# A change to a kernel

A Trainium2 kernel in Tile. Each change is traced through the code before it is run; then its result is given, and at the end why.

## The reference

~~~python
import math
import jax, jax.numpy as jnp
from jax import lax
import numpy as np
D_MODEL = 1024
BATCH = 1
SEQ = 1024
DEPTH = 1
N_HEADS = 8
HEAD_DIM = 64
V_DIM = 2 * HEAD_DIM
ATTN_QK = N_HEADS * 2 * HEAD_DIM
ATTN_V = N_HEADS * V_DIM
Q_BLOCK = 128
POOL_WINDOWS = (2, 4, 8, 16)
N_POOL_GROUPS = len(POOL_WINDOWS)
POOL_GROUP_IN = 128
POOL_IN = N_POOL_GROUPS * POOL_GROUP_IN
POOL_GROUP_OUT = D_MODEL // N_POOL_GROUPS
N_BRANCHES = 2
IN_COLS = 2 * ATTN_QK + ATTN_V + POOL_IN + N_BRANCHES * D_MODEL
D_FF = -(-8 * D_MODEL // (3 * 256)) * 256
ALPHA = (2 * DEPTH) ** 0.25
BETA = (8 * DEPTH) ** -0.25
LN_EPS = 1e-5
RMS_EPS = 1e-5
N_MOD = 6
kernel_name = "hybrid_diffattn_multipool_deepnorm_block"
def alibi_slopes(n_heads):
    return np.array([2.0 ** (-8.0 * (h + 1) / n_heads) for h in range(n_heads)], dtype=np.float32)
def layer_norm(x, g=None, b=None):
    xf = x.astype(jnp.float32)
    mu = jnp.mean(xf, axis=-1, keepdims=True)
    var = jnp.mean(jnp.square(xf - mu), axis=-1, keepdims=True)
    y = (xf - mu) * lax.rsqrt(var + LN_EPS)
    if g is not None:
        y = y * g.astype(jnp.float32) + b.astype(jnp.float32)
    return y.astype(x.dtype)
def modulate(h, shift, scale):
    return h * (1.0 + scale[:, None, :]) + shift[:, None, :]
def diff_attention(q, k, v, lam, slopes, sub_g, lambda_init):
    B, S = q.shape[0], q.shape[1]
    nb = S // Q_BLOCK
    scale = HEAD_DIM ** -0.5
    kpos = jnp.arange(S)
    qb = q.reshape(B, nb, Q_BLOCK, N_HEADS, 2, HEAD_DIM).transpose(1, 0, 2, 3, 4, 5)
    def block(args):
        qblk, i = args
        qpos = i * Q_BLOCK + jnp.arange(Q_BLOCK)
        dist = jnp.abs(qpos[:, None] - kpos[None, :]).astype(jnp.float32)
        bias = -slopes[:, None, None] * dist[None]
        s = jnp.einsum('bqhmd,bkhmd->bhmqk', qblk, k,
                       preferred_element_type=jnp.float32) * scale + bias[None, :, None]
        p = jax.nn.softmax(s, axis=-1)
        a = p[:, :, 0] - lam * p[:, :, 1]
        return jnp.einsum('bhqk,bkhe->bqhe', a, v.astype(jnp.float32))
    o = lax.map(block, (qb, jnp.arange(nb)))
    o = o.transpose(1, 0, 2, 3, 4).reshape(B, S, N_HEADS, V_DIM)
    o = o * lax.rsqrt(jnp.mean(jnp.square(o), axis=-1, keepdims=True) + RMS_EPS)
    o = o * sub_g.astype(jnp.float32) * (1.0 - lambda_init)
    return o.reshape(B, S, ATTN_V).astype(q.dtype)
def multiscale_pool(u, w_pool, pool_scale):
    B, S = u.shape[0], u.shape[1]
    ug = u.astype(jnp.float32).reshape(B, S, N_POOL_GROUPS, POOL_GROUP_IN)
    csum = jnp.concatenate(
        [jnp.zeros((B, 1, N_POOL_GROUPS, POOL_GROUP_IN), jnp.float32), jnp.cumsum(ug, axis=1)], axis=1)
    t = jnp.arange(S)
    half = jnp.array([w // 2 for w in POOL_WINDOWS])
    lo = jnp.clip(t[:, None] - half[None, :], 0, S)
    hi = jnp.clip(t[:, None] + half[None, :], 0, S)
    g_idx = jnp.arange(N_POOL_GROUPS)[None, :]
    win_sum = csum[:, hi, g_idx] - csum[:, lo, g_idx]
    cnt = (hi - lo).astype(jnp.float32)[None, :, :, None]
    pooled = win_sum / cnt - ug
    y = jnp.einsum('bsgc,gce->bsge', pooled, w_pool.astype(jnp.float32))
    y = y.reshape(B, S, D_MODEL) * pool_scale.astype(jnp.float32)
    return y.astype(u.dtype)
def setup_inputs(seed: int = 0) -> dict:
    key = jax.random.key(seed)
    ks = jax.random.split(key, 20)
    n = jax.random.normal
    f32 = jnp.float32
    L, D = DEPTH, D_MODEL
    return {
        "x": n(ks[0], (BATCH, SEQ, D), f32),
        "c": n(ks[1], (BATCH, D), f32),
        "w_ada": n(ks[2], (L, D, N_MOD * D), f32) * (0.5 * D ** -0.5),
        "b_ada": n(ks[3], (L, N_MOD * D), f32) * 0.01,
        "w_in": n(ks[4], (L, D, IN_COLS), f32) * D ** -0.5,
        "lambda_q1": n(ks[5], (L, HEAD_DIM), f32) * 0.1,
        "lambda_k1": n(ks[6], (L, HEAD_DIM), f32) * 0.1,
        "lambda_q2": n(ks[7], (L, HEAD_DIM), f32) * 0.1,
        "lambda_k2": n(ks[8], (L, HEAD_DIM), f32) * 0.1,
        "sub_g": 1.0 + 0.02 * n(ks[9], (L, V_DIM), f32),
        "w_pool": n(ks[10], (L, N_POOL_GROUPS, POOL_GROUP_IN, POOL_GROUP_OUT), f32) * POOL_GROUP_IN ** -0.5,
        "pool_scale": 1.0 + 0.1 * n(ks[11], (L, D), f32),
        "w_out": n(ks[12], (L, D, D), f32) * (BETA * D ** -0.5),
        "ln1_g": 1.0 + 0.02 * n(ks[13], (L, D), f32),
        "ln1_b": 0.02 * n(ks[14], (L, D), f32),
        "w_ffn_in": n(ks[15], (L, D, 2 * D_FF), f32) * D ** -0.5,
        "w_ffn_out": n(ks[16], (L, D_FF, D), f32) * (BETA * D_FF ** -0.5),
        "ln2_g": 1.0 + 0.02 * n(ks[17], (L, D), f32),
        "ln2_b": 0.02 * n(ks[18], (L, D), f32),
    }
def reference(x, c, w_ada, b_ada, w_in, lambda_q1, lambda_k1, lambda_q2, lambda_k2, sub_g,
              w_pool, pool_scale, w_out, ln1_g, ln1_b, w_ffn_in, w_ffn_out, ln2_g, ln2_b):
    B, S, D = x.shape
    slopes = jnp.asarray(alibi_slopes(N_HEADS))
    c_act = jax.nn.silu(c)
    for l in range(DEPTH):
        lambda_init = 0.8 - 0.6 * math.exp(-0.3 * l)
        mod = c_act @ w_ada[l] + b_ada[l]
        sh1, sc1, g1, sh2, sc2, g2 = jnp.split(mod, N_MOD, axis=-1)
        h = modulate(layer_norm(x), sh1, sc1)
        proj = h @ w_in[l]
        q, k, v, u, gates = jnp.split(
            proj, np.cumsum([ATTN_QK, ATTN_QK, ATTN_V, POOL_IN]).tolist(), axis=-1)
        q = q.reshape(B, S, N_HEADS, 2, HEAD_DIM)
        k = k.reshape(B, S, N_HEADS, 2, HEAD_DIM)
        v = v.reshape(B, S, N_HEADS, V_DIM)
        lam = (jnp.exp(jnp.sum(lambda_q1[l].astype(jnp.float32) * lambda_k1[l].astype(jnp.float32)))
               - jnp.exp(jnp.sum(lambda_q2[l].astype(jnp.float32) * lambda_k2[l].astype(jnp.float32)))
               + lambda_init)
        a_out = diff_attention(q, k, v, lam, slopes, sub_g[l], lambda_init)
        p_out = multiscale_pool(u, w_pool[l], pool_scale[l])
        ga, gp = jnp.split(gates, N_BRANCHES, axis=-1)
        mixed = jax.nn.sigmoid(ga) * a_out + jax.nn.sigmoid(gp) * p_out
        y = mixed @ w_out[l]
        x = layer_norm(ALPHA * x + g1[:, None, :] * y, ln1_g[l], ln1_b[l])
        h = modulate(layer_norm(x), sh2, sc2)
        gt, up = jnp.split(h @ w_ffn_in[l], 2, axis=-1)
        y = (jax.nn.silu(gt) * up) @ w_ffn_out[l]
        x = layer_norm(ALPHA * x + g2[:, None, :] * y, ln2_g[l], ln2_b[l])
    return x
_first_inputs = setup_inputs
def setup_inputs(seed=0):
    import zlib
    import numpy as np
    out = dict(_first_inputs(seed))
    spreads = {}
    factors = {'b_ada': 8.0,
     'lambda_q1': 200.0,
     'lambda_k1': 8.0,
     'lambda_q2': 8.0,
     'lambda_k2': 8.0,
     'sub_g': 46.866,
     'pool_scale': 24.286,
     'ln1_g': 21.752,
     'ln1_b': 21.79,
     'ln2_g': 24.916,
     'ln2_b': 24.381,
     'w_ffn_in': 4.001,
     'w_ffn_out': 3.888}
    for name, (base, spread) in spreads.items():
        noise = np.random.default_rng([zlib.crc32(name.encode()), seed]).standard_normal(out[name].shape)
        drawn = base * np.exp(spread * noise) if base else spread * noise
        out[name] = __import__('jax').numpy.asarray(drawn.astype(out[name].dtype))
    for name, factor in factors.items():
        out[name] = (out[name] * factor).astype(out[name].dtype)
    return out
_drawn_inputs = setup_inputs
def setup_inputs(seed=0):
    import zlib
    import numpy as np
    out = dict(_drawn_inputs(seed))
    spreads = {}
    factors = {'sub_g': 2.883, 'ln1_b': 2.696, 'ln2_g': 2.98, 'ln2_b': 2.963}
    for name, (base, spread) in spreads.items():
        noise = np.random.default_rng([zlib.crc32(name.encode()), seed]).standard_normal(out[name].shape)
        drawn = base * np.exp(spread * noise) if base else spread * noise
        out[name] = __import__('jax').numpy.asarray(drawn.astype(out[name].dtype))
    for name, factor in factors.items():
        out[name] = (out[name] * factor).astype(out[name].dtype)
    return out
~~~

## The kernel

This version passes the check below. Parts that the changes do not touch are left out, as marked.

~~~python
import math
from contextlib import ExitStack
import concourse.bass as bass
import concourse.tile as tile
from concourse import mybir
from concourse.masks import make_identity
from concourse._compat import with_exitstack
F32 = mybir.dt.float32
F32R = mybir.dt.float32r
F16 = mybir.dt.float16
I32 = mybir.dt.int32
AF = mybir.ActivationFunctionType
# ... lines 13 to 15 left out
P = 128
S = 1024
D = 1024
KT = D // P
NH = 8
DH = 64
DFF = 2816
NF = DFF // P
HF = 512
ALPHA = 2.0 ** 0.25
EPS = 1e-5
# ... lines 27 to 36 left out
):
# ... lines 38 to 46 left out
    small = ctx.enter_context(tc.tile_pool(name="small", bufs=3))
    big = ctx.enter_context(tc.tile_pool(name="big", bufs=1, reuse_waits="tile"))
    wp = ctx.enter_context(tc.tile_pool(name="wp", bufs=2, reuse_waits="tile"))
    pp = ctx.enter_context(tc.tile_pool(name="pp", bufs=1, space=PSUM))
    dram = ctx.enter_context(tc.tile_pool(name="dram", bufs=1, space=DRAM))
    def ps_s(nm):
        return pp.tile([P, 1024], F32, tag="s", bufs=2, name=nm)
    def ps_g(nm):
        return pp.tile([P, HF], F32, tag="x", bufs=4, name=nm)
    def ps_tr(nm):
        return pp.tile([P, 4, P], F32, tag="x", bufs=4, name=nm)
# ... lines 58 to 60 left out
    x1D = dram.tile([S, D], F32, tag="x1D", name="x1D")
# ... lines 62 to 76 left out
    def rsqrt(y, v, n, nm):
        nc.gpsimd.tensor_tensor(y, v, mhalf[:, 0:n], op=ALU.pow)
    def split(hi, lo, src, eng=None):
        nc.scalar.copy(hi, src)
        (eng or nc.vector).tensor_tensor(lo, src, hi.bitcast(F32), op=ALU.subtract)
# ... lines 82 to 85 left out
    def load_raw(src, nm):
        raw = wp.tile([P, KT, P], F32, tag="raw", bufs=3, name=nm)
        nc.sync.dma_start(raw, src)
        return raw
    def wprep(src, nm, pool=None, pre="w", bufs=2, eng=None):
        raw = load_raw(src, nm + "_r")
# ... lines 92 to 98 left out
    hT_h = big.tile([P, KT, S], F32R, tag="A", name="hT_h")
    hT_l = big.tile([P, KT, S], F32R, tag="B", name="hT_l")
# ... lines 101 to 108 left out
    def ln_stats(src, mv, nm):
        st = small.tile([P, 2, 6], F32, tag="bst", name=nm)
        for i in range(2):
            nc.vector.bn_stats(st[:, i, :], src[:, i * HF:(i + 1) * HF])
        nc.vector.bn_aggr(mv, st)
# ... lines 114 to 116 left out
        nc.gpsimd.tensor_scalar(v, mv, EPS, None, op0=ALU.add)
        rsqrt(y, v, n, nm)
        return y
    def norm(dst, src, nm):
        m = small.tile([P, 2], F32, tag="nmv", name=nm + "mv")
        ln_stats(src, m, nm + "st")
        r = rstd_of(m[:, 1:2], 1, nm + "rs")
        nc.vector.tensor_scalar(dst, src, m[:, 0:1], r, op0=ALU.subtract, op1=ALU.mult)
# ... lines 125 to 130 left out
    def finish(t, z, g, b):
        norm_affine(z, g, b, "n1_%d" % t)
        nc.sync.dma_start(x1D[t * P:(t + 1) * P, :], z)
    acc_tiles = {}
    def ada_step(j, k, pool):
        raw = wp.tile([P, D], F32, tag="raw", bufs=3, name="ada_%d_%d" % (j, k))
# ... lines 137 to 168 left out
    with tc.tile_pool(name="pre", bufs=1, reuse_waits="tile") as pre:
# ... lines 170 to 176 left out
        def ada_load(g):
            for nm, c0 in (("sc", D), ("sh", 0)):
                raw = pre.tile([P, KT, 256], F32, tag="x", bufs=6, name="r%s%d" % (nm, g))
# ... lines 180 to 196 left out
        mv = [pre.tile([P, 2, 2], F32, tag="mv", bufs=4, name="mv%d" % b) for b in range(4)]
        rs = {}
# ... lines 199 to 213 left out
        def ada_gemv(g):
            for nm in ("sc", "sh"):
                accs[nm, g] = pre.tile([P, 256], F32, tag="a" + nm, bufs=2, name="a%s%d" % (nm, g))
            for kk in range(KT):
                for nm in ("sc", "sh"):
                    raw, a = ada[nm, g], accs[nm, g]
# ... lines 220 to 253 left out
        for n, (nm, gg, c0) in enumerate(batch):
# ... lines 255 to 297 left out
    with ExitStack() as ctx2:
        at1 = ctx2.enter_context(tc.tile_pool(name="at1", bufs=1, reuse_waits="tile"))
# ... lines 300 to 311 left out
        def evac_k(h, hf, ps):
            cs = slice(hf * HF, (hf + 1) * HF)
            for m in range(2):
# ... lines 315 to 318 left out
                o = slice((1 - m) * DH, (2 - m) * DH)
                nc.scalar.copy(t[r, cs], ps[r, :])
                nc.vector.tensor_tensor(t[o, cs], ps[r, :], t[r, cs].bitcast(F32), op=ALU.subtract)
        def evac_v(h, hf, ps):
# ... lines 323 to 325 left out
            vT = at1.tile([P, HF], F32, tag="vT", name="vT%d_%d" % (h, hf))
            nc.scalar.copy(vT, ps)
            pt = ps_g("vtr%d_%d" % (h, hf))
            for i in range(4):
                nc.tensor.matmul(pt[:, i * P:(i + 1) * P], vT[:, i * P:(i + 1) * P], ident,
                                 start=True, stop=True, is_transpose=True)
            ks = slice(4 * hf, 4 * hf + 4)
            split(vt[h][0][:, ks, :], vt[h][1][:, ks, :], pt.rearrange("p (a b) -> p a b", b=P))
        pool_on_right = tc.tile_pool(name="pl", bufs=1, side="right", reuse_waits="tile")
        with pool_on_right as pl:
            u, pc = {}, {}
            def u_evac(g, srcs):
# ... lines 338 to 340 left out
                for hf in range(2):
                    nc.scalar.copy(u[g][:, 8 + hf * HF:8 + (hf + 1) * HF], srcs[hf])
            def window(g):
# ... lines 344 to 347 left out
                nc.vector.tensor_tensor(cur[:, lo_:hi_], ug[:, lo_ - 1:hi_ - 1], ug[:, lo_:hi_], op=ALU.add)
                step = 1
                for lev in range(g):
                    nxt = pl.tile([P, S + 16], F32, tag="wb" if lev % 2 == 0 else "wa", name="w%d_%d" % (g, lev))
                    lo_, hi_ = lo_ + step, hi_ - step
                    nc.vector.tensor_tensor(nxt[:, lo_:hi_], cur[:, lo_ - step:hi_ - step],
                                            cur[:, lo_ + step:hi_ + step], op=ALU.add)
# ... lines 355 to 357 left out
                ed = small.tile([P, 16], F32, tag="ed", bufs=2, name="ed%d" % g)
                for n, (t, cnt) in enumerate(edges):
                    nc.vector.scalar_tensor_tensor(ed[:, n:n + 1], cur[:, 8 + t:9 + t], 1.0 / cnt,
                                                   ug[:, 8 + t:9 + t], op0=ALU.mult, op1=ALU.subtract)
                nc.vector.scalar_tensor_tensor(ug[:, 8:8 + S], cur[:, 8:8 + S], 1.0 / (2 * hw), ug[:, 8:8 + S],
                                               op0=ALU.mult, op1=ALU.subtract)
# ... lines 364 to 368 left out
                split(ph, pll, ug[:, 8:8 + S])
                pc[g] = (ph, pll)
            wpl = {}
            def wpool(g):
# ... lines 373 to 376 left out
                split(wh, wl, wr)
                wpl[g] = (wh, wl)
            def pool_mm(g):
                wh, wl = wpl[g]
                ph, pll = pc[g]
                for m in range(2):
                    mi = 2 * g + m
                    for hf in range(2):
                        cs = slice(hf * HF, (hf + 1) * HF)
                        ps = ps_g("pp%d_%d" % (mi, hf))
                        mm3(ps, wh[:, m * P:(m + 1) * P], wl[:, m * P:(m + 1) * P], ph[:, cs], pll[:, cs],
                            True, True)
                        po_ = pl.tile([P, HF], F32, tag="po", bufs=3, name="po%d_%d" % (mi, hf))
# ... lines 390 to 417 left out
        at = ctx2.enter_context(tc.tile_pool(name="at2", bufs=1, reuse_waits="tile"))
# ... lines 419 to 422 left out
        def scores(h, j, zt):
# ... lines 424 to 426 left out
            for m in range(2):
                ps = ps_s("s%d_%d_%d" % (h, j, m))
                q = qd[h, hf, m]
                for kh in range(2):
                    cs = slice(kh * HF, (kh + 1) * HF)
# ... lines 432 to 435 left out
                t = at.tile([P, S], F32, tag="s%d" % m, bufs=2, name="e%d_%d_%d" % (h, j, m))
                nm = small.tile([P, 1], F32, tag="nm", bufs=6, name="nm%d_%d_%d" % (h, j, m))
                o0 = 896 - P * j
                nc.vector.tensor_tensor_reduce(out=t, in0=ps, in1=table[:, o0:o0 + S], scale=-slope,
                                               scalar=3.0e38, op0=ALU.add, op1=ALU.min, accum_out=nm)
                nc.scalar.activation(t, t, AF.Exp, bias=nm, scale=-1.0, accum_out=zt[:, m, j:j + 1])
                s.append(t)
            c1 = small.tile([P, 1], F32, tag="c1", bufs=4, name="c1_%d_%d" % (h, j))
            nc.vector.reciprocal(c1, zt[:, 1, j:j + 1])
            nc.vector.tensor_scalar(c1, c1, nlam, zt[:, 0, j:j + 1], op0=ALU.mult, op1=ALU.mult)
            nc.vector.scalar_tensor_tensor(s[1], s[1], c1, s[0], op0=ALU.mult, op1=ALU.add)
            return s[1]
        def transposes(h, j, a, aT):
            js = slice((j % 2) * P, (j % 2 + 1) * P)
            for q in range(2):
                pt = ps_tr("at%d_%d_%d" % (h, j, q))
                for i in range(4):
                    kt = 4 * q + i
                    nc.tensor.matmul(pt[:, i, :], a[:, kt * P:(kt + 1) * P], ident,
                                     start=True, stop=True, is_transpose=True)
                split(aT[0][:, 4 * q:4 * q + 4, js], aT[1][:, 4 * q:4 * q + 4, js], pt)
        def av(h, g, aT, o_sb, sq):
            ps = ps_av("av%d_%d" % (h, g))
# ... lines 459 to 462 left out
            gs = slice((g % 2) * 256, (g % 2 + 1) * 256)
            nc.scalar.copy(o_sb[:, gs], ps[:, 0:256])
            nc.scalar.activation(sq[:, gs], ps[:, 0:256], AF.Square, scale=OSH)
        def rms(h, hf, sq, zt):
            ps = ps_av("ms%d_%d" % (h, hf))
# ... lines 468 to 470 left out
            nm = "rm%d_%d" % (h, hf)
            ms = small.tile([P, 4], F32, tag="ms", name=nm + "s")
            nc.scalar.copy(ms, ps[:, 0:4])
            zz = small.tile([P, 4], F32, tag="zz", name=nm + "z")
            v = small.tile([P, 4], F32, tag="zv", name=nm + "v")
            mk = small.tile([P, 4], F32, tag="zm", name=nm + "m")
            f = small.tile([P, 4], F32, tag="zf", name=nm + "f")
            z0 = zt[:, 0, 4 * hf:4 * hf + 4]
            eng = nc.gpsimd
            eng.tensor_tensor(zz, z0, z0, op=ALU.mult)
            eng.tensor_scalar(v, zz, EPS * OSH * OSH * P, None, op0=ALU.mult)
            eng.tensor_tensor(v, ms, v, op=ALU.add)
            eng.tensor_scalar(v, v, 1.0 / P, 3.0e38, op0=ALU.mult, op1=ALU.min)
            eng.tensor_scalar(zz, zz, 2.0 ** 40, None, op0=ALU.mult)
            eng.tensor_tensor(mk, zz, ms, op=ALU.subtract)
            eng.tensor_scalar(mk, mk, 0.0, None, op0=ALU.is_gt)
            rsqrt(f, v, 4, nm)
            eng.tensor_tensor(f, f, mk, op=ALU.mult)
            return f
        def mix(h, hf, o_sb, f):
            cs = slice(hf * HF, (hf + 1) * HF)
            nm = "mx%d_%d" % (h, hf)
            pt = at.tile([P, HF], F32, tag="pt", bufs=1, name=nm + "p")
            nc.sync.dma_start(pt, poolD[h * P:(h + 1) * P, cs])
            ps = ps_g(nm + "f")
            bcast_cols(ps, f, 4)
            nc.vector.scalar_tensor_tensor(o_sb, o_sb, subc, ps, op0=ALU.mult, op1=ALU.mult)
            nc.vector.scalar_tensor_tensor(o_sb, gate["a", h][:, cs], 1.0, o_sb, op0=ALU.add, op1=ALU.mult)
            nc.vector.scalar_tensor_tensor(pt, gate["p", h][:, cs], 1.0, pt, op0=ALU.add, op1=ALU.mult)
            nc.vector.tensor_tensor(o_sb, o_sb, pt, op=ALU.add)
# ... lines 501 to 505 left out
            if h == NH - 1 and hf == 0:
                ypart["mh"] = mh
            if h == NH - 1 and hf == 1:
                ypart["mh1"] = mh
            split(mh[:, 0, :], mh[:, 1, :], o_sb)
# ... lines 511 to 516 left out
        def run(key, hf, ev):
            if key[1] < NH:
                ev(key[1], hf, proj(wts[key], hf, "p%s%d_%d" % (key + (hf,))))
        ev_a = lambda hh, hf, ps: evac_gate("a", hh, hf, ps)
        ev_p = lambda hh, hf, ps: evac_gate("p", hh, hf, ps)
        ypart = {}
        def wo_scale(k):
            if k == 0:
                ypart["g1r"] = at.tile([P, D], F32, tag="acc", name="g1r")
                bcast_row(ypart["g1r"], 2)
            ks = slice(k * P, (k + 1) * P)
            raw = wp.tile([P, D], F32, tag="raw", bufs=3, name="wos%d" % k)
            nc.sync.dma_start(raw, wo[ks, :])
            nc.gpsimd.tensor_tensor(raw, raw, ypart["g1r"], op=ALU.mult)
            nc.sync.dma_start(woD[ks, :], raw)
        def wo_prep(k):
            if k == 0:
                ypart["w"] = (big.tile([P, KT, D], F32R, tag="A", name="wo_h"),
                              big.tile([P, KT, D], F32R, tag="B", name="wo_l"))
            raw = wp.tile([P, D], F32, tag="raw", bufs=3, name="wor%d" % k)
            nc.sync.dma_start(raw, woD[k * P:(k + 1) * P, :])
            split(ypart["w"][0][:, k, :], ypart["w"][1][:, k, :], raw)
        def out_load(t, mt):
            ts_ = slice(t * P, (t + 1) * P)
            nk = KT - 1 if t < 6 else KT
            for a in range(2):
                nc.sync.dma_start(mt[a][:, 0:nk, :].bitcast(F32),
                                  mixD[a, 0:nk * P, ts_].rearrange("(k p) s -> p k s", p=P))
        def out_mm(t, mt, ps=None, hfs=(0, 1)):
            ps = ps_s("y%d" % t) if ps is None else ps
            mt = [[m[:, k, :] for k in range(KT)] for m in mt]
            if t < 6:
                for a in range(2):
                    mt[a][KT - 1] = ypart["mh" if t < 4 else "mh1"][:, a, t % 4 * P:(t % 4 + 1) * P]
            for hf in hfs:
                cs = slice(hf * HF, (hf + 1) * HF)
                for k in range(KT):
                    mm3(ps[:, cs], mt[0][k], mt[1][k],
                        ypart["w"][0][:, k, cs], ypart["w"][1][:, k, cs], k == 0, k == KT - 1)
            return ps
        def out_res(t, ps, z, xr=None):
            if xr is None:
                xr = wp.tile([P, D], F32, tag="raw", bufs=3, name="xr%d" % t)
            nc.sync.dma_start(xr, x2[t * P:(t + 1) * P, :])
            nc.vector.scalar_tensor_tensor(z, xr, ALPHA, ps, op0=ALU.mult, op1=ALU.add)
        zs = {}
        def ln_rows():
            t = at.tile([P, 2, D], F32, tag="aTl", name="ln1r")
            nc.sync.dma_start(t[:, 0, :], ln1_g[0:1, :].to_broadcast((P, D)))
            nc.sync.dma_start(t[:, 1, :], ln1_b[0:1, :].to_broadcast((P, D)))
            ypart["ln1"] = (t[:, 0, :], t[:, 1, :])
        mts = {}
        def early_load(t):
            if t == 0 or t == 4:
                mt = [at1.tile([P, KT, P], F32R, tag="kd%d" % a, bufs=2, name="mt%d_%d" % (t, a)) for a in range(2)]
            elif t == 1 or t == 5:
                mt = [at1.tile([P, KT, P], F32R, tag="qd%d" % a, bufs=3, name="mt%d_%d" % (t, a)) for a in range(2)]
            else:
                mt = [at.tile([P, KT, P], F32R, tag="s%d" % a, bufs=2, name="mt%d_%d" % (t, a)) for a in range(2)]
            mts[t] = mt
            out_load(t, mt)
        def early(t):
            ps = out_mm(t, mts[t])
            zs[t] = wp.tile([P, D], F32, tag="whi" if t % 2 == 0 else "wlo", bufs=2, name="z%d" % t)
            out_res(t, ps, zs[t])
# ... lines 582 to 591 left out
        for h in range(NH):
            if h == 0:
                zt = small.tile([P, 2, 8], F32, tag="zt", bufs=2, name="zt0")
# ... lines 595 to 610 left out
            else:
# ... lines 612 to 621 left out
                tail_fill = [lambda: early_load(2), lambda: early_load(3), lambda: early(1),
                             lambda: early_load(4), lambda: early_load(5),
                             lambda: ln_rows(),
                             lambda: rms_mix(h, 1, 0), lambda: finish(0, zs[0], *ypart["ln1"]),
                             lambda: early(2),
                             lambda: rms_mix(h, 1, 1), lambda: finish(1, zs[1], *ypart["ln1"]),
                             lambda: early(3),
                             lambda: finish(2, zs[2], *ypart["ln1"]), lambda: finish(3, zs[3], *ypart["ln1"]),
                             lambda: ypart.update(y4=out_mm(4, mts[4])), lambda: ypart.update(y5=out_mm(5, mts[5]))]
            if h == 0:
                nxt_a = scores(0, 0, zt)
            for j in range(8):
                hf = j // 4
                if j % 4 == 0:
                    o_sb = at.tile([P, HF], F32, tag="o", bufs=2, name="o%d_%d" % (h, hf))
                    sq = at.tile([P, HF], F32, tag="sq", bufs=2, name="sq%d_%d" % (h, hf))
# ... lines 638 to 643 left out
                if j == 7 and not last:
                    zt = small.tile([P, 2, 8], F32, tag="zt", bufs=2, name="zt%d" % n)
# ... lines 646 to 648 left out
                    ada_step(jj, kk, at)
                    if kk == KT - 1:
                        ada_fin(jj)
                elif h >= 4 and j % 2 == 0 and 4 * h + j // 2 < 24:
                    wo_scale(4 * h + j // 2 - 16)
                if pend_av:
                    av(*pend_av.pop())
                if j % 2 == 0:
                    aT = (at.tile([P, KT, 256], F32R, tag="aTh", name="ah%d_%d" % (h, j)),
                          at.tile([P, KT, 256], F32R, tag="aTl", name="al%d_%d" % (h, j)))
                transposes(h, j, cur_a, aT)
                if j % 2 == 1:
                    pend_av.append((h, j // 2, aT, o_sb, sq))
                if last and j == 7:
                    av(*pend_av.pop())
                    for fn in tail_fill:
                        fn()
    hp = ctx.enter_context(ExitStack())
    ffp = hp.enter_context(tc.tile_pool(name="ffp", bufs=1, reuse_waits="tile"))
    h0h = ffp.tile([P, KT, HF], F32R, name="h0h")
    h0l = ffp.tile([P, KT, HF], F32R, name="h0l")
    zxs = ExitStack()
    zxp = zxs.enter_context(tc.tile_pool(name="zx", bufs=1, reuse_waits="tile"))
    zx = zxp.tile([P, 4, D], F32, name="zx")
    evp = hp.enter_context(tc.tile_pool(name="ev", bufs=1, side="right", reuse_waits="tile"))
# ... lines 674 to 704 stand in the diff
    chain = {}
    def prod(ps, w, x, start, stop):
# ... lines 707 to 789 stand in the diff
            r11, r12, r21, r22 = rawg[:, 0:4, :], rawg[:, 4:8, :], rawu[:, 0:4, :], rawu[:, 4:8, :]
            s1, s2 = [evp.tile([P, 4, P], F32, tag="st", bufs=2, name="ws%d_%d" % (f, i)) for i in range(2)]
            s3, s4 = [fi.tile([P, 4, P], F32, tag="st", bufs=2, name="ws%d_%d" % (f, i)) for i in range(2, 4)]
            nc.gpsimd.tensor_tensor(s1, r21, r22, op=ALU.add)
            nc.vector.tensor_tensor(s2, s1, r11, op=ALU.subtract)
            nc.gpsimd.tensor_tensor(s3, r11, r21, op=ALU.subtract)
            nc.vector.tensor_tensor(s4, r12, s2, op=ALU.subtract)
            ops = []
            for i, src in enumerate((s2, s1, s3, s4, r22)):
                o = (fi.tile([P, 4, P], F32R, tag="oh", bufs=7, name="oh%d_%d" % (f, i)),
                     fi.tile([P, 4, P], F32R, tag="ol", bufs=7, name="ol%d_%d" % (f, i)))
                split(*o, src)
                ops.append(o)
            prod(a, ops[0], t2, False, False)
            u2 = ev_tile("u2_%d" % f)
            nc.scalar.copy(u2, a)
            prod(c, ops[1], t1, True, False)
            p5 = ev_tile("p5_%d" % f)
            nc.scalar.copy(p5, c)
            prod(a, ops[2], t3, False, False)
            nc.vector.tensor_tensor(p5, p5, a, op=ALU.add)
            prod(c, ops[3], b22, False, True)
            nc.vector.tensor_tensor(u2, u2, c, op=ALU.add)
            prod(a, ops[4], t4, False, True)
            for half, (g, u) in enumerate(((c11, a), (u2, p5))):
                th = fp.tile([P, HF], F32, tag="th", bufs=4, name="th%d_%d" % (f, half))
                nc.scalar.activation(th, g, AF.Tanh, scale=0.5)
# ... lines 817 to 834 stand in the diff
    mA = big.tile([P, 16, HF], F32, tag="A", name="mA")
    mB = big.tile([P, 16, HF], F32, tag="B", name="mB")
    with tc.tile_pool(name="fo", bufs=1, reuse_waits="tile") as fo:
        m11 = fo.tile([P, NK, HF], F32, name="m11")
        m12, m21 = mA[:, 0:NK, :], mB[:, 0:NK, :]
        opt = lambda tag, nm: fo.tile([P, 2, HF], F32R, tag=tag, bufs=2, name=nm)
        mo = {}
        mo[0] = (opt("moh", "moh0_0"), opt("mol", "mol0_0"))
        e1 = fo.tile([P, 4, HF], F32, name="e1")
        e2 = fo.tile([P, 4, HF], F32, name="e2")
        e3 = fo.tile([P, 4, HF], F32, name="e3")
        t2w = fo.tile([P, NK, HF], F32, name="t2w")
        m22 = fo.tile([P, NK, HF], F32, name="m22")
        tmp = [mA[:, 11:13, :], mA[:, 13:15, :]]
        zb = [mB[:, 11 + 2 * i:13 + 2 * i, :].rearrange("p a b -> p (a b)") for i in range(2)]
        g2r, l2g, l2b, xra, xrb = [m21[:, 2 * i:2 * i + 2, :].rearrange("p a b -> p (a b)") for i in range(5)]
        a = [ps_g("oa%d" % t) for t in range(4)]
        b = []
        for t in range(2):
            s_ = ps_s("ob%d" % t)
            b += [s_[:, 0:HF], s_[:, HF:]]
        def mload(dst, half, k0):
            for p in range(0, NK, 2):
                n = min(2, NK - p)
                nc.sync.dma_start(dst[:, p:p + n, :],
                                  midD[half, k0 + p:k0 + p + n].rearrange("f p c -> p f c"))
        def wblock(i, j, p, n):
            return wfo[(i * NK + p) * P:(i * NK + p + n) * P, j * HF:(j + 1) * HF].rearrange("(f p) c -> p f c", p=P)
        def wload(i, j, p, n, nm):
            r = wp.tile([P, 2, HF], F32, tag="raw", bufs=3, name=nm)
# ... lines 865 to 871 stand in the diff
            if q == 1:
                return m11[:, ps_, :], wload(0, 0, p, n, nm)
            if q == 2:
                return m12[:, ps_, :], wload(1, 0, p, n, nm)
            if q == 6:
                s = tmp[(p // 2) % 2][:, 0:n, :]
                pol(s, m21[:, ps_, :], m22[:, ps_, :], op=ALU.add)
                pol(s, s, m11[:, ps_, :], op=ALU.subtract)
                tw = t2w[:, ps_, :]
                vec(tw, wload(1, 1, p, n, nm + "a"), tw, op=ALU.subtract)
                vec(tw, tw, wload(0, 0, p, n, nm + "b"), op=ALU.add)
                return s, tw
            if q == 5:
                s = tmp[(p // 2) % 2][:, 0:n, :]
                pol(s, m21[:, ps_, :], m22[:, ps_, :], op=ALU.add)
                w = wload(1, 1, p, n, nm)
                vec(w, w, t2w[:, ps_, :], op=ALU.subtract)
                return s, w
            if q == 7:
                s = m11[:, ps_, :]
                pol(s, s, m21[:, ps_, :], op=ALU.subtract)
                w = wload(0, 0, p, n, nm)
                vec(w, t2w[:, ps_, :], w, op=ALU.subtract)
                return s, w
            if q == 3:
                s = m12[:, ps_, :]
                pol(s, s, m22[:, ps_, :], op=ALU.subtract)
                pol(s, s, m11[:, ps_, :], op=ALU.add)
                return s, wload(1, 1, p, n, nm)
            w = wload(1, 0, p, n, nm)
            vec(w, w, t2w[:, ps_, :], op=ALU.subtract)
            return m22[:, ps_, :], w
        def product(q, acc, fresh, close, done, late=0):
            steps = []
            for p in range(0, NK, 2):
                n = min(2, NK - p)
                ms, ws = operand(q, p, n)
                if (q, p) == (1, 0):
                    mh, ml = mo[0]
                else:
                    mh, ml = opt("moh", "moh%d_%d" % (q, p)), opt("mol", "mol%d_%d" % (q, p))
                wh = wp.tile([P, 2, HF], F32R, tag="whi", bufs=2, name="woh%d_%d" % (q, p))
                wl = wp.tile([P, 2, HF], F32R, tag="wlo", bufs=2, name="wol%d_%d" % (q, p))
                split(mh[:, 0:n, :], ml[:, 0:n, :], ms)
                split(wh[:, 0:n, :], wl[:, 0:n, :], ws)
                steps.append((p, n, mh, ml, wh, wl))
                def go(t, st):
                    p, n, mh, ml, wh, wl = st
                    for i in range(n):
                        mm3(acc[t], mh[:, i, t * P:(t + 1) * P], ml[:, i, t * P:(t + 1) * P],
                            wh[:, i, :], wl[:, i, :], fresh and p + i == 0, close and p + i == NK - 1, True)
# ... lines 923 to 927 left out
            for t in range(4):
                for st in steps:
                    go(t, st)
                done(t)
        def out_row(t, tg, c0, c1):
            xr, z = (xra, xrb)[t % 2], zb[t % 2]
            nc.sync.dma_start(xr, x1D[tg * P:(tg + 1) * P, :])
            vec(z[:, HF:], c1, g2r[:, HF:], op=ALU.mult)
            vec(z[:, 0:HF], c0, g2r[:, 0:HF], op=ALU.mult)
            nc.vector.scalar_tensor_tensor(z, xr, ALPHA, z, op0=ALU.mult, op1=ALU.add)
            norm_affine(z, l2g, l2b, "n2_%d" % tg)
            nc.sync.dma_start(out2[tg * P:(tg + 1) * P, :], z)
        product(1, a, True, False, lambda t: nc.scalar.copy(e1[:, t, :], a[t]))
        mload(m12, 0, NK)
        product(2, b, True, True, lambda t: vec(e1[:, t, :], e1[:, t, :], b[t], op=ALU.add))
# ... lines 943 to 947 left out
        product(6, a, False, False, lambda t: nc.scalar.copy(e2[:, t, :], a[t]))
        product(5, b, True, False, lambda t: nc.scalar.copy(e3[:, t, :], b[t]))
        product(7, a, False, False, lambda t: vec(e3[:, t, :], e3[:, t, :], a[t], op=ALU.add))
        g2ps = None
        product(3, b, False, True, lambda t: vec(e2[:, t, :], e2[:, t, :], b[t], op=ALU.add))
        bcast_row2(g2r, 5, b)
        nc.sync.dma_start(l2g, ln2_g[0:1, :].to_broadcast((P, D)))
        nc.sync.dma_start(l2b, ln2_b[0:1, :].to_broadcast((P, D)))
# ... lines 956 to 958 left out
_INS = ['x', 'c', 'w_ada', 'b_ada', 'w_in', 'lambda_q1', 'lambda_k1', 'lambda_q2', 'lambda_k2', 'sub_g',
        'w_pool', 'pool_scale', 'w_out', 'ln1_g', 'ln1_b', 'w_ffn_in', 'w_ffn_out', 'ln2_g', 'ln2_b']
_OUTS = [((1, 1024, 1024), 'float32')]
def kernel(**inputs):
# ... lines 963 to 973 left out
    for i, (shape, dtype) in enumerate(_OUTS):
# ... lines 975 to 981 left out
~~~

## The check

Each version is built for the chip and then run in the instruction-level simulator with its race detector on. The run must end, and the outputs must be finite and agree with the reference within bounds. A version can fail by a data race, a semaphore race, a deadlock, NaN or inf, wrong values, a read of memory that it has not written, or a refusal by the build. The simulator fills memory that was never written with NaN and refuses most reads of bytes that still belong to an earlier tile. Tile gives a tile its slot at its first write; tiles of one tag take their slots in the order in which the code first writes them, while other ready work may be reordered; a deadlock over slots is found when the kernel is built. The race detector takes semaphore waits and drains, with what follows from them, as order. Queue order serves between TensorE's matmuls and transposes, except in the row-tile case below; on another engine it does not order a compute instruction's write after an earlier compute instruction's read, whatever the distance. It also counts as data races, when nothing orders them, two engines on one PSUM bank and 32-partition quadrant, reads included; two matmuls from different row tiles of one tiling mode into one bank and quadrant; and two Pool instructions in which different Q7 cores both read or both write the same 16 partitions, the cores being counted from each operand's start partition. A wait on an engine's compute instruction covers its earlier compute instructions. Most reads of SBUF or PSUM bytes last written under another tensor's name are refused, padding included.

## Change 1, to the kernel above

~~~diff
--- before.py
+++ after.py
@@ -674,31 +674,30 @@
     hrs = ExitStack()
     hrp = hrs.enter_context(tc.tile_pool(name="hr", bufs=1, side="right", reuse_waits="tile"))
     hr = hrp.tile([P, KT, HF], F32, name="hr")
-    def second_mod(pool, x1t, t):
-        nm = "m2_%d" % t
-        js = slice((t % 4) * P, (t % 4 + 1) * P)
-        if t < 4:
-            n2 = x1t
-            dst = pool.tile([P, KT, P], F32, tag="n2", bufs=2, name=nm + "h")
-        else:
-            n2 = pool.tile([P, D], F32, tag="n2", bufs=2, name=nm + "n")
-            dst = hr[:, :, js]
-        norm(n2, x1t, nm)
-        if t < 7:
-            pt = []
-            for q in range(2):
-                p4 = ps_tr(nm + "t%d" % q)
-                pt += [p4[:, i, :] for i in range(4)]
-        else:
-            p8 = ps_s(nm + "t")
-            pt = [p8[:, k * P:(k + 1) * P] for k in range(KT)]
+    def stats_of(src, nm):
+        m = small.tile([P, 2], F32, tag="smv", bufs=8, name=nm + "mv")
+        r = small.tile([P, 1], F32, tag="srs", bufs=8, name=nm + "rs")
+        ln_stats(src, m, nm + "st")
+        nc.gpsimd.tensor_scalar(r, m[:, 1:2], EPS, None, op0=ALU.add)
+        rsqrt(r, r, 1, nm)
+        return m, r
+    def affine(z, st, g, b):
+        m, r = st
+        nc.vector.scalar_tensor_tensor(z, z, m[:, 0:1], g, op0=ALU.subtract, op1=ALU.mult)
+        nc.vector.scalar_tensor_tensor(z, z, r, b, op0=ALU.mult, op1=ALU.add)
+    tcol = lambda t: slice((t % 4) * P, (t % 4 + 1) * P)
+    def turn(t, n2):
+        pt = []
+        for q in range(2):
+            p4 = ps_tr("m2_%dt%d" % (t, q))
+            pt += [p4[:, i, :] for i in range(4)]
         for k in range(KT):
             nc.tensor.matmul(pt[k], n2[:, k * P:(k + 1) * P], ident, start=True, stop=True, is_transpose=True)
+        return pt
+    def modulate(dst, pt):
         for k in range(KT):
             nc.scalar.activation(dst[:, k, :], pt[k], AF.Identity,
                                  bias=modc[:, 24 + k:25 + k], scale=modc[:, 32 + k:33 + k])
-        if t < 4:
-            split(h0h[:, :, js], h0l[:, :, js], dst, nc.gpsimd if t < 3 else None)
     b11 = (h0h[:, 0:4, :], h0l[:, 0:4, :])
     b21 = (h0h[:, 4:8, :], h0l[:, 4:8, :])
     BR = 4
@@ -707,83 +706,139 @@
         for k in range(4):
             mm3(ps, w[0][:, k, :], w[1][:, k, :], x[0][:, k, :], x[1][:, k, :],
                 start and k == 0, stop and k == 3, True)
-    def first(f, rawg):
+    def first_w(f, rawg, eng=None):
         w = (wp.tile([P, KT, P], F32R, tag="whi", bufs=2, name="wg%d_h" % f),
              wp.tile([P, KT, P], F32R, tag="wlo", bufs=2, name="wg%d_l" % f))
-        split(*w, rawg, nc.gpsimd if f < BR else None)
+        split(*w, rawg, eng)
+        return w
+    def first_mm(f, w):
         a = ps_g("fa%d" % f)
         bc = ps_s("fb%d" % f)
         prod(a, [o[:, 0:4, :] for o in w], b11, True, False)
         p1 = evp.tile([P, HF], F32, tag="c11", bufs=4, name="p1_%d" % f)
         nc.scalar.copy(p1, a)
         prod(bc[:, 0:HF], [o[:, 4:8, :] for o in w], b21, True, True)
+        chain[f] = (a, p1, bc)
+    def first_add(f, keep):
+        a, p1, bc = chain[f]
         nc.vector.tensor_tensor(p1, p1, bc[:, 0:HF], op=ALU.add)
-        chain[f] = (a, p1, bc if f >= BR else None)
+        if not keep:
+            chain[f] = (a, p1, None)
     gload = lambda f: load_raw(wcols(wfi, f * P), "rg%d" % f)
     uload = lambda f: load_raw(wcols(wfi, DFF + f * P), "ru%d" % f)
-    with tc.tile_pool(name="cp", bufs=1, reuse_waits="tile") as cp:
-        l1g = cp.tile([P, D], F32, name="l1g")
-        l1b = cp.tile([P, D], F32, name="l1b")
-        nc.sync.dma_start(l1g, ln1_g[0:1, :].to_broadcast((P, D)))
-        nc.sync.dma_start(l1b, ln1_b[0:1, :].to_broadcast((P, D)))
-        mt = {}
-        for t in (6, 7):
-            mt[t] = [cp.tile([P, KT, P], F32R, tag="mt%d" % a, bufs=2, name="mt%d_%d" % (t, a)) for a in range(2)]
-            out_load(t, mt[t])
-        xr = wp.tile([P, D], F32, tag="raw", bufs=3, name="xr4")
+    cps = ExitStack()
+    cp = cps.enter_context(tc.tile_pool(name="cp", bufs=1, reuse_waits="tile"))
+    l1g = cp.tile([P, D], F32, name="l1g")
+    l1b = cp.tile([P, D], F32, name="l1b")
+    nc.sync.dma_start(l1g, ln1_g[0:1, :].to_broadcast((P, D)))
+    nc.sync.dma_start(l1b, ln1_b[0:1, :].to_broadcast((P, D)))
+    mt = {}
+    for t in (6, 7):
+        mt[t] = [cp.tile([P, KT, P], F32R, tag="mt%d" % a, bufs=2, name="mt%d_%d" % (t, a)) for a in range(2)]
+        out_load(t, mt[t])
+    xr = wp.tile([P, D], F32, tag="raw", bufs=3, name="xr4")
+    for t in range(4, 8):
+        zs[t] = zx[:, t - 4, :]
+    vec, pol = nc.vector.tensor_tensor, nc.gpsimd.tensor_tensor
+    s1_, s2_, n2_, pt_, hf_, y_, w_ = {}, {}, {}, {}, {}, {4: ypart["y4"], 5: ypart["y5"]}, {}
+    def R(t):
+        out_res(t, y_[t], zs[t], xr)
+    def S1(t):
+        s1_[t] = stats_of(zs[t], "n1_%d" % t)
+    def A(t):
+        affine(zs[t], s1_[t], l1g, l1b)
+        nc.sync.dma_start(x1D[t * P:(t + 1) * P, :], zs[t])
+    def S2(t):
+        s2_[t] = stats_of(zs[t], "m2_%d" % t)
+    def N(t):
+        n2_[t] = zs[t] if t < 4 else cp.tile([P, D], F32, tag="n2", bufs=2, name="m2_%dn" % t)
+        m, r = s2_[t]
+        nc.vector.tensor_scalar(n2_[t], zs[t], m[:, 0:1], r, op0=ALU.subtract, op1=ALU.mult)
+    def T(t):
+        pt_[t] = turn(t, n2_[t])
+    def M(t):
+        hf_[t] = hr[:, :, tcol(t)] if t > 3 else cp.tile([P, KT, P], F32, tag="n2", bufs=2, name="m2_%dh" % t)
+        modulate(hf_[t], pt_[t])
+    def H(t, eng=None):
+        split(h0h[:, :, tcol(t)], h0l[:, :, tcol(t)], hf_[t], eng)
+    def X(t):
+        js = tcol(t)
+        x12, x22 = hr[:, 0:4, js], hr[:, 4:8, js]
+        vec(x12, x12, b11[0][:, :, js].bitcast(F32), op=ALU.subtract)
+        vec(x12, x12, b11[1][:, :, js].bitcast(F32), op=ALU.subtract)
+    def big_ops():
+        oA = big.tile([P, 4, 4, HF], F32R, tag="A", name="oA")
+        oB = big.tile([P, 4, 4, HF], F32R, tag="B", name="oB")
+        return (oA[:, 0], oA[:, 1]), (oA[:, 2], oA[:, 3]), (oB[:, 0], oB[:, 1]), (oB[:, 2], oB[:, 3])
+    cut = lambda o, t: (o[0][:, :, tcol(t)], o[1][:, :, tcol(t)])
+    tt2 = {}
+    def B22h(t):
+        nc.scalar.copy(cut(b22, t)[0], hr[:, 4:8, tcol(t)])
+    def B22l(t):
+        o = cut(b22, t)
+        pol(o[1], hr[:, 4:8, tcol(t)], o[0].bitcast(F32), op=ALU.subtract)
+    def X2(t):
+        x12, x22 = hr[:, 0:4, tcol(t)], hr[:, 4:8, tcol(t)]
+        tt2[t] = x22 if t < 7 else evp.tile([P, 4, P], F32, tag="st", bufs=2, name="t2s")
+        vec(tt2[t], x22, x12, op=ALU.subtract)
+        nc.scalar.copy(cut(t2, t)[0], tt2[t])
+    def X2l(t):
+        o = cut(t2, t)
+        vec(o[1], tt2[t], o[0].bitcast(F32), op=ALU.subtract)
+    with tc.manual_schedule(engines={nc.vector.engine, nc.gpsimd.engine, nc.tensor.engine, nc.scalar.engine}):
+        S2(0); N(0); S2(1); N(1)
+        R(4); S1(4); S2(2); A(4); N(2); S2(4); S2(3); N(4); N(3)
+        T(0); T(1); M(0)
+        y_[6] = out_mm(6, mt[6], None, (0,))
+        R(5); S1(5); A(5); S2(5)
+        H(0, nc.gpsimd); M(1); N(5); H(1, nc.gpsimd)
+        T(4); M(4)
+        w_[0] = first_w(0, gload(0), nc.gpsimd)
+        out_mm(6, mt[6], y_[6], (1,))
+        T(2); T(3)
+        R(6); S1(6); X(4); A(6); S2(6); M(2); H(2, nc.gpsimd); M(3); N(6); H(3)
+        y_[7] = out_mm(7, mt[7], None, (0,))
+        T(5); M(5)
+        w_[1] = first_w(1, gload(1), nc.gpsimd)
+        X(5)
+        out_mm(7, mt[7], y_[7], (1,))
+        t2, t3, t4, b22 = big_ops()
+        T(6)
+        B22h(4); B22h(5); M(6)
+        B22l(4); R(7); S1(7)
+        first_mm(0, w_[0])
+        B22l(5); X2(4); X2l(4); A(7); S2(7); B22h(6); B22l(6)
+        X2(5); X2l(5); N(7); first_add(0, False)
+        w_[2] = first_w(2, gload(2), nc.gpsimd)
+        first_mm(1, w_[1])
+        X(6); X2(6); X2l(6)
+        T(7); M(7)
+        X(7); X2(7); X2l(7); B22h(7); first_add(1, False); B22l(7)
+        w_[3] = first_w(3, gload(3), nc.gpsimd)
+        cps.close()
+        zxs.close()
+        o1 = hp.enter_context(tc.tile_pool(name="o1", bufs=1, reuse_waits="tile")).tile([P, KT, HF], F32R, name="o1")
+        t1 = (o1[:, 0:4, :], o1[:, 4:8, :])
         for t in range(4, 8):
-            zs[t] = zx[:, t - 4, :]
-        out_res(4, ypart["y4"], zs[4], xr)
-        second_mod(cp, zs[0], 0)
-        finish(4, zs[4], l1g, l1b)
-        second_mod(cp, zs[1], 1)
-        y6 = out_mm(6, mt[6])
-        out_res(5, ypart["y5"], zs[5], xr)
-        second_mod(cp, zs[2], 2)
-        finish(5, zs[5], l1g, l1b)
-        second_mod(cp, zs[3], 3)
-        y7 = out_mm(7, mt[7], None, (0,))
-        second_mod(cp, zs[4], 4)
-        out_mm(7, mt[7], y7, (1,))
-        out_res(6, y6, zs[6], xr)
-        finish(6, zs[6], l1g, l1b)
-        second_mod(cp, zs[5], 5)
-        out_res(7, y7, zs[7], xr)
-        first(0, gload(0))
-        second_mod(cp, zs[6], 6)
-        finish(7, zs[7], l1g, l1b)
-        first(1, gload(1))
-        second_mod(cp, zs[7], 7)
-    oA = big.tile([P, 4, 4, HF], F32R, tag="A", name="oA")
-    oB = big.tile([P, 4, 4, HF], F32R, tag="B", name="oB")
-    zxs.close()
-    o1 = hp.enter_context(tc.tile_pool(name="o1", bufs=1, reuse_waits="tile")).tile([P, KT, HF], F32R, name="o1")
-    t1 = (o1[:, 0:4, :], o1[:, 4:8, :])
-    t2 = (oA[:, 0], oA[:, 1])
-    t3 = (oA[:, 2], oA[:, 3])
-    t4 = (oB[:, 0], oB[:, 1])
-    b22 = (oB[:, 2], oB[:, 3])
+            split(*cut(t1, t), hr[:, 0:4, tcol(t)])
+        first_mm(2, w_[2])
+        first_mm(3, w_[3])
+        first_add(2, False)
+        first_add(3, False)
     with tc.tile_pool(name="fp", bufs=1, reuse_waits="tile") as fp:
         def ev_tile(nm):
             return fp.tile([P, HF], F32, tag="ev", bufs=4, name=nm)
-        def hsum(t):
-            js = slice((t % 4) * P, (t % 4 + 1) * P)
-            x12, x22 = hr[:, 0:4, js], hr[:, 4:8, js]
-            f2 = evp.tile([P, 4, P], F32, tag="st", bufs=2, name="h2s%d" % t)
-            f3 = evp.tile([P, 4, P], F32, tag="st", bufs=2, name="h3s%d" % t)
-            vec, pol = nc.vector.tensor_tensor, nc.gpsimd.tensor_tensor
-            cut = lambda o: (o[0][:, :, js], o[1][:, :, js])
-            pol(f3, x22, x12, op=ALU.subtract)
-            vec(x12, x12, b11[0][:, :, js].bitcast(F32), op=ALU.subtract)
-            vec(x12, x12, b11[1][:, :, js].bitcast(F32), op=ALU.subtract)
-            vec(f2, x22, x12, op=ALU.subtract)
-            split(*cut(t2), f2)
-            split(*cut(t1), x12)
-            split(*cut(t3), f3, nc.gpsimd)
-            vec(f2, b21[0][:, :, js].bitcast(F32), f2, op=ALU.subtract)
-            vec(f2, f2, b21[1][:, :, js].bitcast(F32), op=ALU.add)
-            split(*cut(b22), x22, nc.gpsimd)
-            split(*cut(t4), f2)
+        def X3(t):
+            f4 = evp.tile([P, 4, P], F32, tag="st", bufs=2, name="h4s%d" % t)
+            c11h, c11l = [o.bitcast(F32) for o in cut(b11, t)]
+            c21h, c21l = [o.bitcast(F32) for o in cut(b21, t)]
+            x = hr[:, 4:8, tcol(t)]
+            pol(x, tt2[t], c11h, op=ALU.subtract)
+            vec(f4, c21h, tt2[t], op=ALU.subtract)
+            pol(x, x, c11l, op=ALU.subtract)
+            vec(f4, f4, c21l, op=ALU.add)
+            split(*cut(t3, t), x)
+            split(*cut(t4, t), f4)
         def rest(f, rawg, rawu, fi):
             a, c11, bc = chain.pop(f)
             c = (ps_s("fc%d" % f) if bc is None else bc)[:, HF:]
@@ -817,18 +872,15 @@
                 nc.vector.scalar_tensor_tensor(th, th, 1.0, g, op0=ALU.add, op1=ALU.mult)
                 nc.vector.scalar_tensor_tensor(th, th, 0.5, u, op0=ALU.mult, op1=ALU.mult)
                 (nc.gpsimd if f == NF - 1 else nc.sync).dma_start(midD[half, f], th)
-        hsum(4)
-        hsum(5)
-        first(2, gload(2))
-        hsum(6)
-        first(3, gload(3))
-        hsum(7)
+        for t in range(4, 8):
+            X3(t)
         hrs.close()
         with tc.tile_pool(name="fi", bufs=1, reuse_waits="tile") as fi:
             for f in range(NF):
                 rawg, rawu = gload(f), uload(f)
                 if f >= BR:
-                    first(f, rawg)
+                    first_mm(f, first_w(f, rawg))
+                    first_add(f, True)
                 rest(f, rawg, rawu, fi)
     hp.close()
     NK = NF // 2
@@ -865,7 +917,6 @@
             nc.sync.dma_start(r[:, 0:n, :], wblock(i, j, p, n))
             return r[:, 0:n, :]
         mload(m11, 0, 0)
-        vec, pol = nc.vector.tensor_tensor, nc.gpsimd.tensor_tensor
         def operand(q, p, n):
             ps_ = slice(p, p + n)
             nm = "w%d_%d" % (q, p)
~~~

### Trace

1. Hunks in diff order.
 - `second_mod` becomes `stats_of`, `affine`, `turn`, `modulate`. New small tags are `smv` and `srs` (8 bufs). All transposes now use PSUM tag `x`, with no `ps_s` for t = 7.
 - `first` is split into `first_w`, `first_mm`, `first_add`. Tags are `whi`/`wlo`, `x`, `s`, `c11`.
 - `cp` becomes an ExitStack. R, S1, A, S2, N, T, M, H, X, X2, X2l, B22h, B22l run inside `tc.manual_schedule` over four engines. `oA`/`oB` (tags A, B) are made earlier, and `o1` is made inside the block.
 - `hsum` becomes `X3`. It reads `tt2` and writes `hr` in place, `f4` (tag `st`, 2 bufs), t3 and t4.
 - The f loop calls the split functions. The later `vec, pol` line is removed because it moved up.

2. PSUM tag `s`, two slots of two banks. Do the slots free in time? On entry y4 and y5 hold both. `R(4)` precedes `y_[6]`, `R(5)` precedes `y_[7]`, `R(6)` precedes fb0 and waits on y6 (fb0 comes after `R(7)` is issued), and `R(7)` precedes fb1. `first_add(0, False)` precedes fb2 and `first_add(1, False)` precedes fb3. No wait points back at a later instruction on its own engine.

3. PSUM tag `x`, four single banks. T0 and T1 take four. T4 takes T0's after `M(0)`, T2 takes T1's after `M(1)`, T3 takes T4's after `M(4)`. T5 follows `M(2)`, T6 follows `M(3)`, fa0 and fa1 follow `M(5)`, T7 follows `M(6)`, fa2 and fa3 follow `M(7)`. In each case the M call is printed ahead of its taker, so this closes.

4. Tag `n2`, two slots. First writes in order: N4, M0, M1, N5, M2, M3, N6, N7. At `N(5)` the slots hold n4 and h1. Is there a cycle, since `T(4)` is printed after `N(5)`? `T(4)` is on TensorE and needs `N(4)` and `M(0)`, not `N(5)`; H(1) is on ScalarE and Pool. At `N(6)` the holders are n5 and h3. `H(3)` subtracts on VectorE after `N(6)`, so it cannot free h3 first. But `T(5)` on TensorE needs only `N(5)`, `M(2)` and y7's first half, whose `s` slot came free at `R(5)`. With each engine keeping its own order there is no cycle. The internals of `manual_schedule` are not printed.

5. Tags `whi`/`wlo`. zs[0] and zs[2] sit in `whi`, zs[1] and zs[3] in `wlo`. `first_w(0, ...)` follows T0 and T1; `first_w(1, ...)` follows T2 and T3. `first_w(2, ...)` follows `first_mm(0, w_[0])`, and `first_w(3, ...)` follows `first_mm(1, w_[1])`. Tag `raw` has xr plus gload 0 and 1; gload 2 comes after `R(7)` and can take xr's slot.

6. Small tags: twelve stats over eight slots. The ninth, `S1(6)`, can reuse the slot freed by `N(0)`. The growth is sixteen small tiles, and the total of the pool cannot be formed from the printed lines. The `pow` in place in `rsqrt(r, r, 1, nm)` runs on Pool over SBUF, and Tile orders it after the add.

7. Tags A and B. wo_h and wo_l are last read by `out_mm(7, mt[7], y_[7], (1,))`. `big_ops()` is printed after that, and `B22h(4)` is the first writer of `oB`. `cps.close()` then `zxs.close()` keep the left stack in order, and `o1` then takes that space.

8. Algebra. The removed code made t1 = x12 − b11, t2 = x22 − t1, t3 = x22 − x12 (original x12), t4 = b21 − t2. The new code makes t2 in `X2` as `vec(tt2[t], x22, x12, op=ALU.subtract)` after `X(t)` took b11 off x12. Then t3 = t2 − b11 equals x22 − x12 + b11 − b11, which agrees. t4 must be b21 − t2.

9. Is x22 saved before `X2` overwrites it? `tt2[t] = x22 if t < 7 else evp.tile(...)`, so for t = 4, 5, 6 t2 lands in `hr[:, 4:8, tcol(t)]`. B22h(4) and B22l(4) precede X2(4); B22l(5) precedes X2(5); B22h(6) and B22l(6) precede X2(6). For t = 7 the separate tile spares x22 until B22h(7) and B22l(7). `X2l` reads `tt2` before X3. These close.

10. `X3(4)`, with t = 4 and columns 0:128:
 - `x = hr[:, 4:8, tcol(t)]`, and `tt2[4]` is also `hr[:, 4:8, tcol(4)]`. These are the same tensor, the same blocks 4 to 7 and the same 128 columns.
 - `pol(x, tt2[t], c11h, op=ALU.subtract)` writes t2 − c11h into those bytes.
 - `vec(f4, c21h, tt2[t], op=ALU.subtract)` is the next line and reads `tt2[4]`. Is it still t2? Tile tracks RAW in program order, so VectorE waits for Pool's write and reads t2 − c11h, giving f4 = c21h − t2 + c11h.
 - `pol(x, x, c11l, ...)` then waits for that read, and x ends as the right t3.
 - `vec(f4, f4, c21l, op=ALU.add)` adds only c21l. Nothing takes c11h back out.
 So t4 has an extra c11h.

11. Other trips. X3(5) and X3(6) have the same alias. In X3(7) `tt2[7]` is the `t2s` tile, separate from `hr`, so t4 is right there. The fault covers columns 0:384 of t4, which are tokens 512 to 895.

12. Does the extra term reach the output? `split(*cut(t4, t), f4)` stores it, and `prod(a, ops[4], t4, False, True)` adds r22 times it into `a`. `a` enters the tanh gate as `u` of half 0, `((c11, a), (u2, p5))`: c11 is the gate and `a` the multiplier. The result is written to midD and then multiplied by w_ffn_out. c11h is a full modulated LayerNorm value of order one, and w_ffn_in is scaled by 4.001, so the error is as large as the signal. No rounding bound would hide it.

13. Could step 10 be a race instead? Both accesses are ordinary tile accesses outside any critical section, in the normally scheduled part, and Tile emits the semaphore for the overlap. They are ordered, wrongly for the arithmetic. Tag `st` in X3: t2s holds one slot until X3(7) and h4s4 to h4s7 take turns in the other. Slots come from a free pool, so this does not jam.

14. The remaining f loop: `first_mm(f, first_w(f, rawg))` then `first_add(f, True)` keeps bc in the chain for f ≥ 4, and for f < 4 None gives a new `fc` tile, as `rest` expects. The values stay finite.

15. Weighing. The certain fault is the alias in X3 for t = 4, 5, 6: Pool overwrites t2 in `hr` before the VectorE read for t4. It occurs on every schedule. Less certain are the unseen space total and the slot handling of `manual_schedule`, where steps 2 to 5 found no cycle. The forecast is a run that ends, with finite but wrong outputs.

Verdict before the run: it gives wrong values (chance of passing: 4 in 100).

### Result

The version gave wrong values.

~~~text
output 0 (1, 1024, 1024): relative error 1.465e-01 (under 2e-2 is asked for); farthest at (0, 299, 148): -61.828983306884766 for 117.2574462890625
~~~

## Trying a fix

Steps 10 and 11 found it. Token 299 is column 299 of the first half, fed by `a`, hence within t4's bad columns 0:384; relative error 1.465e-01 fits. `c21h - tt2[t]` must be read before Pool overwrites `hr`; swapping the two lines also keeps t3 in place.

~~~diff
--- before.py
+++ after.py
@@ -834,6 +834,6 @@
             c21h, c21l = [o.bitcast(F32) for o in cut(b21, t)]
             x = hr[:, 4:8, tcol(t)]
+            vec(f4, c21h, tt2[t], op=ALU.subtract)
             pol(x, tt2[t], c11h, op=ALU.subtract)
-            vec(f4, c21h, tt2[t], op=ALU.subtract)
             pol(x, x, c11l, op=ALU.subtract)
             vec(f4, f4, c21l, op=ALU.add)
~~~

With the read first, `f4` becomes c21h minus t2, and Pool's write of `x` waits for that read, so t3 and t4 both come out as the algebra of step 8 asks. No tile, slot or space is added. The first `f4` write may now stand ahead of `x`, which opens no cycle in tag `st`. The remaining risk is a second wrong value hidden beneath the first; the printed operands show none. Chance of passing: 93 in 100.

The patched version passed the check.

The run confirms that the swap cures the fault: t2 is read while `hr` still holds it, with values within bounds and no race reported; the patched version was not run on a chip. The patch adds no wait in kind, since the two accesses at t = 4 to 6 were already ordered, and gives up no part of the change. A separate `tt2` tile for every t would mend it too, at a cost in space.

## Why change 1 failed

The rule comes from the code: a value that is still needed must be read before it is overwritten in place. Tile keeps the printed order of a write and a read of the same bytes of a tile, whichever names they go by, so an early overwrite is computed faithfully.

Before the change `hsum` put t2 and x22 − x12 in two separate `st` tiles, `f2` and `f3`. It wrote nothing over x22, and it wrote over x12 and `f2` only after the reads that needed their old values. A chip that keeps the ordering would compute the same wrong numbers (not run).

The trace in hindsight. Steps 8 to 10 decided it: the required t4, then the shared bytes in `X3(4)`, with the leftover c11h worked out correctly.

Step 11 is false where it says "columns 0:384 of t4, which are tokens 512 to 895". The x12 and x22 in t2 come from those tokens, but its b11 comes from tokens 0 to 383, and t4's product goes into `a`, which is half 0, so the damaged outputs are tokens 0 to 383; step 12 itself had half 0.

Recounted and right: twelve stats with `S1(6)` ninth, and the four `x` banks of step 3.

Steps 4 and 6 rested on the unprinted `manual_schedule` and pool total. The first run reached an output comparison and the patched version passed, so neither a slot deadlock nor a space refusal arose.

To carry over. When a rewrite reuses a buffer in place under a second name, expand both names to their bytes and check that every reader of the old value is written before the overwrite.
